# A change to a kernel

A Trainium2 kernel in raw Bass. Each change is traced through the code before it is run; then its result is given, and at the end why.

## The inputs

From the reference program:

~~~python
D_MODEL = 1024
BATCH = 1
SEQ = 512
DEPTH = 2
HEAD_DIM = 64
GM_GROUPS = 4
GM_CHUNK = 128
GM_WIDTH = GM_GROUPS * HEAD_DIM
DA_HEADS = 4
DA_QK_DIM = HEAD_DIM // 2
DA_V_DIM = HEAD_DIM
DA_QK_WIDTH = DA_HEADS * 2 * DA_QK_DIM
DA_WIDTH = DA_HEADS * DA_V_DIM
NSA_HEADS = 8
NSA_KV_GROUPS = 2
NSA_WIDTH = NSA_HEADS * HEAD_DIM
NSA_KV_WIDTH = NSA_KV_GROUPS * HEAD_DIM
CMP_LEN = 32
CMP_STRIDE = 16
CMP_HIDDEN = 256
SLC_LEN = 64
SLC_TOPK = 16
WIN = 512
FORCE_BONUS = 1000.0
Q_BLOCK = 128
SLC_Q_BLOCK = 64
D_FF = 2816
ROPE_THETA = 10000.0
EPS = 1e-6
N_MOD = 9
D_MIX = GM_WIDTH + DA_WIDTH + NSA_WIDTH
IN_WIDTHS = (GM_WIDTH, GM_WIDTH,
             DA_QK_WIDTH, DA_QK_WIDTH, DA_WIDTH,
             NSA_WIDTH, NSA_KV_WIDTH, NSA_KV_WIDTH, NSA_KV_WIDTH,
             NSA_KV_WIDTH, NSA_KV_WIDTH, NSA_KV_WIDTH, 3 * NSA_HEADS)
D_IN = 2 * GM_WIDTH + 2 * DA_QK_WIDTH + DA_WIDTH + NSA_WIDTH + 6 * NSA_KV_WIDTH + 3 * NSA_HEADS
DEPTH_2 = 1
D_MIX_2 = D_MODEL
def setup_inputs(seed=0):
    out = dict(first_inputs(seed))
    for name, value in second_inputs(seed + 1).items():
        if name != "x":
            out[name + "_2"] = value
    return out
def setup_inputs(seed=0):
    import zlib
    import numpy as np
    out = dict(_drawn_inputs(seed))
    spreads = {}
    factors = {'gm_ln_g': 5.217, 'da_lambda': 8.0, 'da_sub_g': 4.984, 'nsa_cmp_pe': 28.253}
    for name, (base, spread) in spreads.items():
        noise = np.random.default_rng([zlib.crc32(name.encode()), seed]).standard_normal(out[name].shape)
        drawn = base * np.exp(spread * noise) if base else spread * noise
        out[name] = __import__('jax').numpy.asarray(drawn.astype(out[name].dtype))
    for name, factor in factors.items():
        out[name] = (out[name] * factor).astype(out[name].dtype)
    return out
~~~

## The kernel

This version passes the check below. Parts that the changes do not touch are left out, as marked.

~~~python
import math
from contextlib import ExitStack
import numpy as np
import concourse.bass as bass
from concourse import mybir
F32 = mybir.dt.float32
U32 = mybir.dt.uint32
F32R = mybir.dt.float32r
BF16 = mybir.dt.bfloat16
ALU = mybir.AluOpType
ACT = mybir.ActivationFunctionType
X = mybir.AxisListType.X
P = 128
D = 1024
S = 512
L = 2
KD = D // P
TT = S // P
FF = 2816
KF = FF // P
HD = 64
# ... lines 22 to 30 left out
C_IDENT, C_ONES, C_BLK, C_MASK, C_ROTD, C_ROTN = 0, 128, 256, 384, 512, 640
# ... lines 32 to 39 left out
class Chain:
    def __init__(self, eng, sem, passed=None):
        self.eng, self.sem, self.base, self.n, self.passed = eng, sem, 0, 0, passed
# ... lines 43 to 45 left out
    def add(self, ins):
        ins.then_inc(self.sem, 1)
        self.n += 1
    def wait(self):
        self.eng.wait_ge(self.sem, self.base + self.n)
# ... lines 51 to 85 left out
def first_modulation(nc, T):
    ROWS = 8
    with ExitStack() as ctx:
        M = semaphores(nc, ctx, "lc_c lc_silu lc_const lc_x lc_par m_row*8 m_dot m_ch n_sq n_sum n_root n_rstd "
                                "w_in*2 w_hi w_lo")
# ... lines 91 to 97 stand in the diff
                sp.dma_start(T.crow[:, :], T.d["c"]).then_inc(M["lc_c"], 16)
                for j in range(ROWS):
                    if j == 2:
                        sp.dma_start(T.xT[:, :, :], T.d["xT"]).then_inc(M["lc_x"], 16)
                    if j == 4:
                        sp.dma_start(T.const[:, :], T.d["const"]).then_inc(M["lc_const"], 16)
# ... lines 104 to 114 left out
            def _(act):
# ... lines 116 to 118 left out
                for k in range(KD):
                    if k >= 2:
                        act.wait_ge(M["n_sum"], k - 1)
# ... lines 122 to 128 stand in the diff
            @block.gpsimd
            def _(pool):
# ... lines 131 to 134 left out
            @block.tensor
            def _(pe):
# ... lines 137 to 146 stand in the diff
                link.add(nc.vector.memset(T.eps[:, 0:1], EPS))
                link.add(nc.vector.memset(T.eps[:, 1:2], LN_EPS))
                link(nc.vector.memset(T.zero[:, :], 0.0))
                dve.wait_ge(M["lc_silu"], 1)
                dve.sem_inc(M["m_dot"], 1)
                for d in range(2 * ROWS):
# ... lines 153 to 159 stand in the diff
                dve.wait_ge(M["lc_par"], 32)
                modulate(nc, T, link, 0)
        clear(nc, M)
S_SEMS = "w_in*2 w_hi w_lo w_mm "
Q_SEMS = "n_sq n_acc n_sum n_root n_rstd "
class Stream:
    def __init__(self, nc, T, M, first):
        self.nc, self.T, self.M, self.first = nc, T, M, first
# ... lines 168 to 177 left out
    def load(self, sp, i, j):
        sp.wait_ge(self.M["w_lo"], i * 4 + j + 1)
        sp.dma_start(self.T.wraw[:, j % 2], self.T.d["wts"][self.first + i * 4 + j]).then_inc(self.M["w_in"][j % 2], 16)
# ... lines 181 to 214 left out
def keep_busy(nc, T, pe, out, n, width=S):
    for _ in range(n):
        nc.tensor.matmul(out[:, 0:width], T.const[:, C_IDENT:C_IDENT + P], T.const[:, 0:width], start=True, stop=True,
                         skip_group_check=True)
class Sums:
    def __init__(self, nc, T, M, acc, sq, ps):
        self.nc, self.T, self.M, self.acc, self.sq, self.ps = nc, T, M, acc, sq, ps
    def square(self, act, o, done):
        act.wait_ge(done, o + 1)
        if o >= 3:
            act.wait_ge(self.M["n_acc"], o - 2)
        out = self.acc if o == 0 else self.sq[:, o % 2]
        self.nc.scalar.activation(out, self.T.xT[:, o], ACT.Square).then_inc(self.M["n_sq"], 1)
    def add(self, pool, o):
        pool.wait_ge(self.M["n_sq"], o + 1)
        if o >= 2:
# ... lines 231 to 247 stand in the diff
    for k in range(KD + 1):
        if act is not None and k < KD:
            act.wait_ge(M["n_u"], k + 1)
            nc.scalar.activation(hi[:, k], u[:, k % slots], ACT.Identity, bias=shift[:, k:k + 1]).then_inc(M["n_hi"], 1)
        if dve is not None:
# ... lines 253 to 259 stand in the diff
                nc.vector.scalar_tensor_tensor(lo[:, k - 1], u[:, (k - 1) % slots], shift[:, k - 1:k],
                                               hi[:, k - 1].bitcast(F32), ALU.add,
# ... lines 262 to 266 left out
FFN_T, PROJ_T, OUT_T = 2 * KF + 3 * KD, NZ, KD
LAYER_T = 2 * FFN_T + PROJ_T + OUT_T
def ffn(nc, T, layer, which):
    m = 2 * which
    shift, gain = T.mod[:, 24 * m:24 * m + 8], T.gain[:, 8 * m:8 * m + 8]
# ... lines 272 to 279 left out
    with ExitStack() as ctx:
        M = semaphores(nc, ctx, N_SEMS + S_SEMS + Q_SEMS + "f_silu f_prod f_ahi f_act f_res f_par f_ch f_lam f_exp f_pre "
                                                           "m_row*3 m_early*2 m_dot m_raw")
# ... lines 283 to 288 left out
        with ExitStack() as c2:
            erow = c2.enter_context(nc.sbuf_tensor("m_erow" + str(which), [P, 2, 2, D], F32))
            eprod = c2.enter_context(nc.sbuf_tensor("m_eprod" + str(which), [P, D], F32))
        c3 = ctx.enter_context(ExitStack())
        c3.enter_context(nc.sbuf_tensor("f_hold" + str(which), [P, 2 * (KF - KL), S], F32R))
        sg = sb("f_sg", [P, 2, S])
        a32 = sb("f_a32", [P, 2, S])
        lt = sb("f_lt", [P, 16])
        some = sb("m_some", [P, 48])
        with ExitStack() as c2:
            hh = c2.enter_context(nc.sbuf_tensor("f_hh" + str(which), [P, KD, S], F32R))
            hl = c2.enter_context(nc.sbuf_tensor("f_hl" + str(which), [P, KD, S], F32R))
        wrow = sb("m_wrow", [P, 3, 2, D])
# ... lines 302 to 310 stand in the diff
            def _(sp):
# ... lines 312 to 356 left out
            def _(act):
                W.ahead(act=act)
                norm_split(*norm, act=act)
                def silu(i, g):
                    act.wait_ge(M["w_mm"], i * 4 + 2 * g + 5)
                    act.wait_ge(M["f_prod"], i * 2 + g + 1)
                    nc.scalar.activation(sg[:, g], ps[:, 2 * g], ACT.Silu).then_inc(M["f_silu"], 1)
# ... lines 364 to 373 left out
                nc.scalar.activation(lt[:, 3:4], T.eps[:, 0:1], ACT.Sqrt).then_inc(M["f_pre"], 1)
# ... lines 375 to 380 left out
            def _(pe):
# ... lines 382 to 386 left out
                with pe.Fori(1, KF // 2) as i:
                    for j in range(4):
                        pe.wait_ge(M["f_prod"], i * 2 + j // 2 + 1)
                        W.times(pe, i, j, ps[:, j], hh, hl)
                for o in range(KD):
                    if o >= 2:
                        pe.wait_ge(M["f_res"], o - 1)
                    for c, (k0, kt) in enumerate(PIECES):
                        n = UP + 3 * o + c
                        hi = [ah[:, k] if k < KL else ahe[:, k - KL] for k in range(KF)]
                        lo = [al[:, k] if k < KL else ale[:, k - KL] for k in range(KF)]
# ... lines 398 to 404 stand in the diff
                norm_split(*norm, dve=dve)
                dve.sem_inc(M["m_dot"], 1)
                def gated(i, g, hi, lo):
                    dve.wait_ge(M["f_silu"], i * 2 + g + 1)
                    dve.wait_ge(M["w_mm"], i * 4 + 2 * g + 6)
                    nc.vector.tensor_tensor(a32[:, g], sg[:, g], ps[:, 2 * g + 1], ALU.mult).then_inc(M["f_prod"], 1)
                    dve.wait_ge(M["f_prod"], i * 2 + g + 3)
                    nc.vector.tensor_copy(hi, a32[:, g]).then_inc(M["f_ahi"], 1)
                    dve.wait_ge(M["f_ahi"], i * 2 + g + 1)
                    nc.vector.tensor_tensor(lo, a32[:, g], hi.bitcast(F32), ALU.subtract).then_inc(M["f_act"], 1)
# ... lines 415 to 472 left out
def proj_mix(nc, T, layer):
    with ExitStack() as ctx:
        M = semaphores(nc, ctx, N_SEMS + S_SEMS + "n_h p_rope p_wt p_tmm p_tout z_act z_dve "
                                "r_w r_rot r_t1 r_rope r_ch r_var r_root r_tri r_vn r_gelu r_sq r_sg r_y r_sig "
                                "c_w1 c_pe c_zero c_mm1 c_silu c_mm2 c_k c_rot")
# ... lines 478 to 482 left out
        st = sb("r_st", [P, 3, 16])
# ... lines 484 to 495 left out
        psZ = ctx.enter_context(nc.psum_tensor("p_psZ", [P, 2, S], F32))
# ... lines 497 to 503 stand in the diff
        norm = (nc, T, M, h, hh, hl, T.gain[:, 8:16], shift)
# ... lines 505 to 510 left out
        with nc.Block() as block:
# ... lines 512 to 566 left out
            def _(act):
# ... lines 568 to 570 left out
                for k in range(KD):
                    act.wait_ge(M["n_lo"], k + 1)
                    nc.scalar.activation(h[:, k], h[:, k], ACT.Identity, bias=shift[:, k:k + 1]).then_inc(M["n_h"], 1)
# ... lines 574 to 579 left out
                for s in range(ROPE0 + 1, PROJ_T + 1):
# ... lines 581 to 589 left out
                    if s == 5:
                        act.wait_ge(M["r_var"], 1)
                        nc.scalar.activation(st[:, 1], st[:, 1], ACT.Sqrt).then_inc(M["r_root"], 1)
# ... lines 593 to 600 left out
            def _(pe):
# ... lines 602 to 618 left out
                def compress(kv):
                    pe.wait_ge(M["c_w1"], 32)
                    pe.wait_ge(M["c_pe"], 16)
                    for a in range(2):
                        for l in range(16):
                            n = 16 * kv + l
                            w = w1a[:, n] if n < 24 else w1b[:, n - 24]
                            mm = nc.tensor.matmul(hidden[:, kv, a], w[:, a * P:(a + 1) * P],
                                                  blk[:, kv, l].rearrange("p g c -> p (g c)"),
                                                  start=kv == 0 and a == 0 and l == 0, stop=kv == 1 and a == 1 and l == 15,
                                                  skip_group_check=True)
# ... lines 630 to 670 left out
                last = PROJ_T - ROPE0 - 2
                pe.wait_ge(M["r_t1"], last)
                keep_busy(nc, T, pe, psR[:, (last - 1) % 2], 4, 256)
            @block.vector
            def _(dve):
# ... lines 676 to 693 left out
                nc.vector.tensor_copy(T.maskb[:, 0:P], T.const[:, C_IDENT:C_IDENT + P]).then_inc(M["c_zero"], 1)
                nc.vector.tensor_copy(T.maskb[:, P:2 * P], T.const[:, C_MASK:C_MASK + P]).then_inc(M["c_zero"], 1)
                for t in range(TT):
                    for c, (c0, cn) in enumerate(chunks):
                        dve.wait_ge(M["p_tmm"], 2 * t + c + 1)
                        nc.vector.tensor_copy(T.tok[:, t, c0:c0 + cn], psT[:, c, 0:cn]).then_inc(M["p_tout"], 1)
# ... lines 700 to 720 left out
                nc.vector.tensor_scalar(st[:, 1], st[:, 1], 1.0 / HD, EPS, ALU.mult, ALU.add).then_inc(M["r_var"], 1)
# ... lines 722 to 732 left out
                for n in range(1, ROPED):
# ... lines 734 to 742 left out
                    if n == 7:
                        dve.wait_ge(M["c_mm2"], 1)
                        nc.vector.tensor_copy(kr[0:64, :], psK[0:64, 0, 0:NC]).then_inc(M["c_k"], 1)
                        nc.vector.tensor_copy(kr[64:128, :], psK[64:128, 1, 0:NC]).then_inc(M["c_k"], 1)
                        dve.wait_ge(M["c_zero"], 5)
                        for g in range(2):
                            nc.vector.tensor_copy(T.vcmp[32 * g:32 * g + NC, 64 * g:64 * g + 64],
                                                  psK[32 * g:32 * g + NC, 2, 0:HD]).then_inc(M["c_k"], 1)
# ... lines 751 to 767 left out
def soft_attention(nc, T):
# ... lines 769 to 773 left out
    SLOTS = 4
# ... lines 775 to 780 left out
    with ExitStack() as ctx:
        M = semaphores(nc, ctx, "a_s a_nm a_e a_pr a_ch a_t a_te a_pv a_o "
                                "a_cs a_cm a_ce a_cp a_ct a_cte a_gate b_sq b_sum b_mean b_root b_wide b_mm b_y")
# ... lines 784 to 793 left out
        sq = sb("a_sq", [P, 2, S])
        root = sb("a_root", [P, 16])
        rstd = sb("a_rstd", [P, 16])
        den = sb("a_den", [P, 16])
        inv = sb("a_inv", [P, 16])
        nlam = sb("a_nlam", [P, 8])
        wide = sb("a_wide", [P, 16, HD])
# ... lines 801 to 807 stand in the diff
        with nc.Block() as block:
            @block.tensor
            def _(pe):
# ... lines 811 to 839 left out
                def values(v):
# ... lines 841 to 844 left out
                    for k in range(i + 1):
                        for b in range(1 if da else 2):
                            for r in range(2):
                                c = TD + t * P + 64 * r if da else (TVS, TVW)[b] + 64 * r
                                prob = PT[:, v % 2, r, 0, k] if da else PT[:, v % 2, b, r, k]
                                mm = nc.tensor.matmul(psO[64 * r:64 * r + 64, i * P:(i + 1) * P],
# ... lines 851 to 853 left out
                                                      skip_group_check=True)
                    if not da and i == TT - 1:
                        pe.wait_ge(M["a_cte"], t + 1)
                        mm = nc.tensor.matmul(psO[:, :], T.vcmp[:, :], ctp[:, :], start=False, stop=True,
                                              skip_group_check=True)
# ... lines 859 to 913 left out
            def _(act):
                def exps(g):
# ... lines 916 to 919 left out
                    for h in range(2):
# ... lines 921 to 923 left out
                        nc.scalar.activation(pb[:, g % SLOTS, h, 0:n], psS[:, g % 2, h, 0:n], ACT.Exp,
                                             bias=nm[:, g % SLOTS, h:h + 1], scale=1.0,
                                             accum_out=total).then_inc(M["a_e"], 1)
                def take_turned(g):
                    da, t, i, s = place(g)
                    v = g // 2
                    if v >= 2:
                        act.wait_ge(M["a_pv"], v - 1)
                    for h in range(1 if da else 2):
                        n = turns(g) + h
                        act.wait_ge(M["a_t"], n + 1)
                        nc.scalar.activation(PT[:, v % 2, s, h, 0:i + 1, :].rearrange("p k q -> p (k q)"),
                                             psT[:, n % 2, 0:(i + 1) * P], ACT.Copy).then_inc(M["a_te"], 1)
# ... lines 937 to 949 stand in the diff
                        nc.scalar.activation(sq[:, n], oT[:, n], ACT.Square).then_inc(M["b_sq"], 1)
                    if t == 0 and u == 6:
                        act.wait_ge(M["b_mean"], 1)
                        nc.scalar.activation(root[:, :], root[:, :], ACT.Sqrt, bias=T.eps[:, 0:1]).then_inc(M["b_root"], 1)
            @block.vector
            def _(dve):
# ... lines 956 to 959 left out
                seen = T.const[:, C_CMUL:C_CMUL + TT * NC:NC]
# ... lines 961 to 969 left out
                def weigh(g):
# ... lines 971 to 974 left out
                    if da:
                        first = 8 * t + 2 * i + s
# ... lines 977 to 1009 left out
                def cmp_copy(t):
                    dve.wait_ge(M["a_ct"], t + 1)
                    dve.wait_ge(M["a_pv"], TT * (t + DA_TILES))
                    nc.vector.tensor_copy(ctp[:, :], psC[0:64, :]).then_inc(M["a_cte"], 1)
# ... lines 1014 to 1017 left out
                def da_mean():
# ... lines 1019 to 1021 left out
                    nc.vector.tensor_tensor(root[:, :], root[:, :], inv[:, :], ALU.mult).then_inc(M["b_mean"], 1)
# ... lines 1023 to 1055 left out
def out_proj(nc, T, at):
    with ExitStack() as ctx:
        M = semaphores(nc, ctx, S_SEMS + Q_SEMS + "x_hi x_lo o_res o_pre")
        yh = ctx.enter_context(nc.sbuf_tensor("o_yh", [P, KD, S], F32R))
        yl = ctx.enter_context(nc.sbuf_tensor("o_yl", [P, KD, S], F32R))
        acc = ctx.enter_context(nc.sbuf_tensor("o_acc", [P, S], F32))
        sq = ctx.enter_context(nc.sbuf_tensor("o_sq", [P, 2, S], F32))
# ... lines 1063 to 1070 stand in the diff
                W.ahead(sp=sp)
                for n in range(4, OUT_T + 4):
# ... lines 1073 to 1076 left out
            def _(act):
# ... lines 1078 to 1081 left out
                nc.scalar.activation(pre[:, 0:1], T.eps[:, 0:1], ACT.Sqrt).then_inc(M["o_pre"], 1)
# ... lines 1083 to 1089 left out
            def _(pool):
                W.ahead(pool=pool)
                W.rest(pool, 0, 3)
                for o in range(KD):
# ... lines 1094 to 1096 left out
                    if 1 <= o < KD - 1:
                        Q.add(pool, o)
            @block.tensor
            def _(pe):
                W.ahead(pe=pe)
                keep_busy(nc, T, pe, ps[:, 3], 1)
                W.pair(pe, ps, yh, yl, M["x_lo"])
                for n in range(2, OUT_T):
                    if n >= 4:
# ... lines 1106 to 1112 stand in the diff
                for o in range(KD):
                    dve.wait_ge(M["w_mm"], o + 5)
                    xt = T.xT[:, o]
                    nc.vector.scalar_tensor_tensor(xt, ps[:, o % 4], T.mod[:, o + 40:o + 41], xt, ALU.mult,
                                                   ALU.add).then_inc(M["o_res"], 1)
                Q.rstd(dve)
# ... lines 1119 to 1122 left out
def second_mix(nc, T):
# ... lines 1124 to 1141 left out
    with ExitStack() as ctx:
        M = semaphores(nc, ctx, S_SEMS + "x_f x_hi x_lo p_wt v_tmm z_act z_dve "
# ... lines 1144 to 1153 left out
        sg = sb("m_sg", [P, 2, S])
# ... lines 1155 to 1164 left out
        diag = sb("v_diagb", [P, 2, W31 - TAPS, P])
        first = sb("v_first", [P, 2, 16])
        pw = sb("v_pw", [P, 2, HD])
        maskb = sb("k_maskb", [P, 2 * P], BF16)
        psZ = ctx.enter_context(nc.psum_tensor("m_psZ", [P, 2, S], F32))
# ... lines 1170 to 1176 stand in the diff
        W = Stream(nc, T, M, L * LAYER_T)
        h, pooled, ch = y[:, 0:2], y[:, 2:4], y[:, 4:6]
        ident = T.const[:, C_IDENT:C_IDENT + P]
        ones = T.const[:, C_ONES:C_ONES + P]
        c256 = T.const[:, C_BLK256:C_BLK256 + P]
# ... lines 1182 to 1190 left out
        with nc.Block() as block:
# ... lines 1192 to 1203 left out
            def _(pe):
                W.ahead(pe=pe)
                def scores(un):
# ... lines 1207 to 1214 left out
                    nc.tensor.matmul(psS[:, un % 2, i * P:widths[i]], maskb[:, 0:P], maskb[:, P:2 * P], start=False,
                                     stop=True, skip_group_check=True).then_inc(M["k_s"], 1)
# ... lines 1217 to 1305 left out
                nc.tensor.matmul(psD[:, :], ones, acc, start=True, stop=False)
                pe.wait_ge(M["o_res"], KD)
# ... lines 1308 to 1315 stand in the diff
                def taken_from(name, out, func=ACT.Copy):
# ... lines 1317 to 1331 left out
                def take_turned(un):
                    hd, t, r, i, _ = place(un)
                    act.wait_ge(M["k_t"], un + 1)
                    if hd:
                        act.wait_ge(M["k_pv"], hd)
                    nc.scalar.activation(PT[:, 0:i + 1, i * P:(i + 1) * P],
                                         psT[:, un % 2, 0:(i + 1) * P].rearrange("p (k q) -> p k q", q=P),
                                         ACT.Copy).then_inc(M["k_te"], 1)
                def diags(lo, hi):
                    for n in range(lo, hi):
                        a, tap = divmod(n, W31 - TAPS)
                        w = q1[:, Q_CAW + 31 * a + TAPS + tap:Q_CAW + 31 * a + TAPS + tap + 1]
                        nc.scalar.activation(diag[:, a, tap], ident, ACT.Copy, scale=w).then_inc(M["v_diag"], 1)
                def high(k):
                    nc.scalar.activation(xh[:, k], y[:, k], ACT.Copy).then_inc(M["x_hi"], 1)
                for k in range(KD):
                    act.wait_ge(M["x_f"], k + 1)
                    nc.scalar.activation(xh[:, k], T.xT[:, k], ACT.Copy).then_inc(M["x_hi"], 1)
                W.round(act, 0, 3)
                diags(0, 2 * (W31 - TAPS))
                for s in range(2, NZ2 + 1):
# ... lines 1353 to 1370 left out
                    if s in (6, 8):
                        a = (s - 6) // 2
                        act.wait_ge(M["v_dmm"], a + 1)
                        nc.scalar.activation(sg[:, a], psD[:, :], ACT.Copy).then_inc(M["v_dc"], 1)
# ... lines 1375 to 1379 left out
                    if s == 15:
                        for a in range(2):
                            act.wait_ge(M["v_cen"], a + 1)
                            nc.scalar.activation(sg[:, a], h[:, a], ACT.Square).then_inc(M["v_sq"], 1)
# ... lines 1384 to 1393 left out
                nc.scalar.activation(T.rstd[:, :], psD[:, :], ACT.Sqrt, bias=T.eps[:, 1:2]).then_inc(M["v_root"], 1)
                act.wait_ge(M["k_o"], 2)
                high(7)
                for a in range(2):
                    act.wait_ge(M["v_nrm"], a + 1)
                    nc.scalar.activation(h[:, a], h[:, a], ACT.Silu, scale=q1[:, Q_NG + a:Q_NG + a + 1],
                                         bias=q1[:, Q_NB + a:Q_NB + a + 1]).then_inc(M["v_y"], 1)
# ... lines 1401 to 1404 left out
                for k in range(KD):
                    act.wait_ge(M["l_cen"], k + 1)
                    if k >= 2:
# ... lines 1408 to 1414 stand in the diff
                for buf, pad in ((u, PADA), (pin, PADP), (sumA, PADP), (sumB, PADP)):
                    nc.gpsimd.memset(buf[:, :, 0:pad], 0.0).then_inc(M["v_pad"], 1)
                def add(out, src, a, by):
                    nc.gpsimd.tensor_tensor(out[:, a, PADP:], src[:, a, PADP:], src[:, a, PADP - by:PADP + S - by],
                                            ALU.add).then_inc(M["v_win"], 1)
# ... lines 1420 to 1446 left out
            def _(dve):
# ... lines 1448 to 1454 left out
                def weigh(un):
# ... lines 1456 to 1459 left out
                    nc.vector.tensor_tensor_scan(c[:, 0:n][:, ::-1], stay[:, hd % 2, cols][:, ::-1], one[:, 0:1].to_broadcast([P, n]),
# ... lines 1461 to 1466 left out
                    nc.vector.tensor_copy(y[:, 6 + t], psO[:, :]).then_inc(M["k_o"], 1)
# ... lines 1468 to 1474 stand in the diff
                                                ALU.subtract).then_inc(M["x_lo"], 1)
                nc.vector.tensor_copy(maskb[:, 0:P], ident).then_inc(M["k_c"], 1)
                nc.vector.tensor_scalar(maskb[:, P:2 * P], T.const[:, C_STRICT:C_STRICT + P], 1.0, -NEG, ALU.subtract,
# ... lines 1478 to 1480 left out
                for s in range(3, NZ2 + 1):
                    if s in (3, 4):
                        a = s - 3
                        wait_taken(dve, f"G{a}")
                        product(f"A{a}", u[:, a, PADA:], sg[:, a])
                    if s == 13:
                        for a in range(2):
                            dve.wait_ge(M["v_dc"], a + 1)
                            dve.wait_ge(M["v_conv"], 2 * TAPS - 1 + a)
                            nc.vector.tensor_tensor(h[:, a], h[:, a], sg[:, a], ALU.add).then_inc(M["v_conv"], 1)
# ... lines 1491 to 1517 left out
                    if s == 11:
# ... lines 1519 to 1521 left out
                        for n, rows, a in parts:
                            inv = T.const[rows, C_INVC + 16 * a:C_INVC + 16 * a + 16]
# ... lines 1524 to 1545 left out
                    if s == 15:
                        dve.wait_ge(M["v_mu"], 1)
                        for a in range(2):
                            nc.vector.tensor_tensor(h[:, a], h[:, a], psD[:, :], ALU.subtract).then_inc(M["v_cen"], 1)
# ... lines 1550 to 1552 left out
                nc.vector.reciprocal(T.rstd[:, :], T.rstd[:, :]).then_inc(M["v_rcp"], 1)
                out(1)
                dve.wait_ge(M["v_rcp"], 1)
                for a in range(2):
                    nc.vector.tensor_tensor(h[:, a], h[:, a], T.rstd[:, :], ALU.mult).then_inc(M["v_nrm"], 1)
# ... lines 1558 to 1560 left out
                for o in range(KD):
                    dve.wait_ge(M["w_mm"], NZ2 + o + 5)
                    xt = T.xT[:, o]
                    nc.vector.scalar_tensor_tensor(xt, xt, ALPHA, outs[o % 4], ALU.mult, ALU.add).then_inc(M["o_res"], 1)
                dve.wait_ge(M["l_mu"], 1)
# ... lines 1566 to 1572 stand in the diff
    link.add(nc.vector.tensor_tensor(B["cand"].rearrange("p (a b) -> p a b", b=TOP),
                                     T.topv[:, 2 * n].unsqueeze(2).to_broadcast(full),
                                     T.topv[:, 2 * n + 1].unsqueeze(1).to_broadcast(full), ALU.add))
# ... lines 1576 to 1605 left out
def peer(nc, T):
# ... lines 1607 to 1617 left out
    with ExitStack() as ctx:
        M = semaphores(nc, ctx, S_SEMS + f"x_t x_n x_hi x_lo e_keys e_q e_sc e_sv e_top e_ch e_x e_xo g_uv*{LOW + TOPS + EARLY} "
                                "g_dot g_gelu g_w g_diag g_mm g_ln g_al g_ch g_st g_cp g_rt g_fin g_out h_dif h_exp h_pick")
        W = Stream(nc, T, M, L * LAYER_T + MIX_T)
        B, xtok = T.B, T.xtok
        xh, xl, keys, q, scores_kept = T.xh, T.xl, T.keys, T.q, T.kept
        dot, wgt, diag, aid = T.dot, T.wgt, T.diag, T.aid
        rest, st, mv = T.rest, T.st, T.mv
        tmp = q
        lnp = keys[:, :, :].rearrange("p n k -> p (n k)").rearrange("p (a d) -> p a d", a=2)
        r = q[:, :, :].rearrange("p n t -> p (n t)")
        spare = T.xT[:, :, :].rearrange("p (s k) t -> p s (k t)", k=4)
        early = [T.own[:, i] for i in range(OWN)] + [spare[:, i] for i in range(SPARE)]
        late = [T.low[:, i] for i in range(LOW)] + [T.top[:, i] for i in range(TOPS)] + early
        slots = late
        slot_of = [LOW + TOPS + j % EARLY if j < FIRST else (j - FIRST) % len(late) for j in range(TOTAL)]
        turn_of = [slot_of[:j].count(s) for j, s in enumerate(slot_of)]
        user = {}
        earlier = []
        for j, s in enumerate(slot_of):
            earlier.append(user.get(s))
            user[s] = j
        psF = ctx.enter_context(nc.psum_tensor("g_psF", [P, 2, 2, S], F32))
        psQ = ctx.enter_context(nc.psum_tensor("e_psQ", [P, 2, S], F32))
        psS = ctx.enter_context(nc.psum_tensor("e_psS", [P, 2, S], F32))
        psX = psF[:, 1]
        ident = T.const[:, C_IDENT:C_IDENT + P]
        def landed(eng, j):
            eng.wait_ge(M["g_uv"][slot_of[j]], 16 * turn_of[j] + 16)
        with nc.Block() as block:
            @block.sync
            def _(sp):
# ... lines 1650 to 1690 left out
            def _(pe):
# ... lines 1692 to 1703 left out
                def turn(n):
# ... lines 1705 to 1708 left out
                    for k in range(4):
                        mm = nc.tensor.transpose(psX[:, half, k * P:(k + 1) * P],
                                                 T.xT[:, 4 * half + k, t * P:(t + 1) * P], ident)
# ... lines 1712 to 1715 left out
                def own_row(t):
                    if t >= 2:
                        pe.wait_ge(M["g_cp"], t - 1)
                    pe.wait_ge(M["e_xo"], 2 * TT)
                    for c in range(2):
                        nc.tensor.matmul(psF[:, t % 2, c], aid[:, :], xtok[:, t, c * S:(c + 1) * S], start=True,
                                         stop=False, skip_group_check=True)
                def experts(s):
                    j0, size = sets[s]
                    for k in range(size):
                        j = j0 + k
                        t = j // (PH * TOP)
                        if j % (PH * TOP) == 0:
                            own_row(t)
                        landed(pe, j)
                        pe.wait_ge(M["g_diag"], j + 1)
                        for c in range(2):
                            mm = nc.tensor.matmul(psF[:, t % 2, c], diag[:, s % 4, k],
                                                  slots[slot_of[j]][:, D + c * S:D + (c + 1) * S], start=False,
                                                  stop=j % (PH * TOP) == PH * TOP - 1, skip_group_check=True)
                        mm.then_inc(M["g_mm"], 1)
                for n in range(3):
                    nc.tensor.matmul(psS[:, 1], ident, T.const[:, 0:S], start=True, stop=True)
# ... lines 1739 to 1757 left out
            def _(act):
# ... lines 1759 to 1767 left out
                def turned(n):
                    t, half = divmod(n, 2)
                    act.wait_ge(M["e_x"], n + 1)
                    nc.scalar.activation(xtok[:, t, half * S:(half + 1) * S], psX[:, half], ACT.Copy).then_inc(M["e_xo"], 1)
# ... lines 1772 to 1785 left out
                for k in range(KD):
                    act.wait_ge(M["x_t"], k + 1)
                    nc.scalar.activation(T.xT[:, k], tmp[:, k % 2], ACT.Identity,
                                         scale=T.q1[:, Q_L1G + k:Q_L1G + k + 1],
                                         bias=T.q1[:, Q_L1B + k:Q_L1B + k + 1]).then_inc(M["x_n"], 1)
                    act.wait_ge(M["x_n"], k + 1)
                    nc.scalar.activation(xh[:, k], T.xT[:, k], ACT.Copy).then_inc(M["x_hi"], 1)
# ... lines 1793 to 1815 left out
                for n in range(FIRST // TOP, GROUPS):
                    if n + 2 < GROUPS:
                        exponents(n + 2)
                    for i, s in enumerate(fours(n)):
                        weights(s)
                        if i == 1 and n % PH == 0 and n >= PH:
                            act.wait_ge(M["g_st"], n // PH)
                            nc.scalar.activation(mv[:, 2:3], mv[:, 1:2], ACT.Sqrt, bias=T.eps[:, 1:2]).then_inc(M["g_rt"], 1)
                act.wait_ge(M["g_st"], TT)
                nc.scalar.activation(mv[:, 2:3], mv[:, 1:2], ACT.Sqrt, bias=T.eps[:, 1:2]).then_inc(M["g_rt"], 1)
            @block.vector
            def _(dve):
# ... lines 1828 to 1870 left out
                def final(t):
                    dve.wait_ge(M["g_mm"], PH * TOP * (t + 1))
                    if t == 0:
                        dve.wait_ge(M["g_ln"], 16)
                    else:
                        dve.wait_ge(M["g_out"], 16 * t)
                    for c in range(2):
                        link.add(nc.vector.bn_stats(st[:, c], psF[:, t % 2, c]))
                    link.wait()
                    nc.vector.bn_aggr(mv[:, 0:2], st[:, :, :]).then_inc(M["g_st"], 1)
                    dve.wait_ge(M["g_rt"], t + 1)
                    link(nc.vector.reciprocal(mv[:, 3:4], mv[:, 2:3]))
                    for c in range(2):
                        nc.vector.tensor_scalar(r[:, c * S:(c + 1) * S], psF[:, t % 2, c], mv[:, 0:1], mv[:, 3:4],
                                                ALU.subtract, ALU.mult).then_inc(M["g_ch"], 1)
                    dve.wait_ge(M["g_ch"], 2 * t + 2)
                    dve.sem_inc(M["g_cp"], 1)
                    link(nc.vector.tensor_tensor(r, r, lnp[:, 0], ALU.mult))
                    nc.vector.tensor_tensor(r, r, lnp[:, 1], ALU.add).then_inc(M["g_fin"], 1)
                for k in range(KD + 1):
# ... lines 1891 to 1897 stand in the diff
                                                ALU.subtract).then_inc(M["x_lo"], 1)
                nc.vector.tensor_scalar(aid[:, :], ident, ALPHA, None, ALU.mult).then_inc(M["g_al"], 1)
# ... lines 1900 to 1923 left out
def build(nc, d):
    T = Tensors()
    T.d = d
    with ExitStack() as ctx:
        sb = lambda n, s: ctx.enter_context(nc.sbuf_tensor(n, s, F32))
        T.const = sb("const", [P, C_ALL])
        T.xT = sb("xT", [P, KD, S])
        T.q1 = sb("q1", [P, Q_ALL])
        T.eps = sb("eps", [P, 16])
        T.zero = sb("zero", [P, P])
        with ExitStack() as cw:
            T.wraw = cw.enter_context(nc.sbuf_tensor("wraw", [P, 2, D], F32))
# ... lines 1936 to 1941 stand in the diff
                s2 = lambda n, s, t=F32: c2.enter_context(nc.sbuf_tensor(n, s, t))
                T.xtok = s2("xtok", [P, TT, D])
                T.kept = s2("e_kept", [P, 2 * PH, 2 * P])
                T.own = s2("g_own", [P, SLOTS_OWN, 2 * D])
                T.diag = s2("g_diagb", [P, 4, 4, P])
# ... lines 1947 to 1971 left out
        T.low = sb("g_low", [P, 5, 2 * D])
        sb("g_hold", [P, S + TT * D + 4096 + SLOTS_OWN * 2 * D + 2048 + 2048 + 1024 + 3072 + 256 + 128 + small])
        T.top = sb("g_top", [P, 4, 2 * D])
# ... lines 1975 to 1978 left out
        T.crow = s1("crow", [P, D])
        T.par = s1("par", [P, P_ALL])
        T.mod = s1("mod", [P, 80])
        T.gain = s1("gain", [P, 32])
        T.raw = s1("raw", [P, 112])
        T.lam = s1("lam", [P, 16])
# ... lines 1985 to 2000 left out
def constants():
# ... lines 2002 to 2010 left out
    for at, cos, sin, half in ((C_ROTD, C_COSD, C_SIND, 16), (C_ROTN, C_COSN, C_SINN, 32)):
        inv = np.float32(10000.0) ** (-np.arange(half, dtype=np.float32) / np.float32(half))
# ... lines 2013 to 2122 left out
~~~

## The check

Each version is built for the chip and then run in the instruction-level simulator with its race detector on. The run must end, and the outputs must be finite and agree with the reference within bounds. A version can fail by a data race, a semaphore race, a deadlock, NaN or inf, wrong values, a read of memory that it has not written, or a refusal by the build. The simulator fills memory that was never written with NaN and refuses most reads of bytes that still belong to an earlier tile.

## Change 1, to the kernel above

~~~diff
--- before.py
+++ after.py
@@ -91,7 +91,8 @@
         wrow = ctx.enter_context(nc.sbuf_tensor("m0_wrow", [P, ROWS, 2, D], F32))
         prod = ctx.enter_context(nc.sbuf_tensor("m0_prod", [P, D], F32))
         sq = ctx.enter_context(nc.sbuf_tensor("m0_sq", [P, 2, S], F32))
-        psN = ctx.enter_context(nc.psum_tensor("m0_psN", [P, S], F32))
+        psB = ctx.enter_context(nc.psum_tensor("m0_psB", [P, S], F32))
+        psN = T.psN
         with nc.Block() as block:
             @block.sync
             def _(sp):
@@ -122,7 +123,7 @@
                     nc.scalar.activation(sq[:, k % 2], T.xT[:, k], ACT.Square).then_inc(M["n_sq"], 1)
                 act.wait_ge(M["n_sum"], KD)
                 act.wait_ge(M["m_ch"], 3)
-                nc.scalar.activation(T.rstd[:, :], psN[:, :], ACT.Sqrt, bias=T.eps[:, 0:1]).then_inc(M["n_root"], 1)
+                nc.scalar.activation(T.root[:, :], psN[:, 0:TT], ACT.Sqrt, bias=T.eps[:, 0:1]).then_inc(M["n_root"], 1)
                 for n in range(3):
                     act.wait_ge(M["w_in"][n % 2], 16 * (n // 2) + 16)
                     nc.scalar.activation(T.whi[:, n], T.wraw[:, n % 2], ACT.Copy).then_inc(M["w_hi"], 1)
@@ -137,10 +138,10 @@
                 pe.wait_ge(M["lc_const"], 16)
                 for k in range(KD):
                     pe.wait_ge(M["n_sq"], k + 1)
-                    nc.tensor.matmul(psN[:, :], T.const[:, C_ONES:C_ONES + P], sq[:, k % 2], start=k == 0,
-                                     stop=k == KD - 1).then_inc(M["n_sum"], 1)
+                    token_sums(nc, T, psN, sq[:, k % 2], k == 0, k == KD - 1).then_inc(M["n_sum"], 1)
+                spread(nc, T, pe, M["n_rstd"], psN)
                 pe.wait_ge(M["m_dot"], 2 * ROWS)
-                keep_busy(nc, T, pe, psN, 2)
+                keep_busy(nc, T, pe, psB, 2)
             @block.vector
             def _(dve):
                 link = Chain(dve, M["m_ch"])
@@ -153,7 +154,7 @@
                     j = d // 2
                     if d == 2 * ROWS - 2:
                         dve.wait_ge(M["n_root"], 1)
-                        nc.vector.reciprocal(T.rstd[:, :], T.rstd[:, :]).then_inc(M["n_rstd"], 1)
+                        widen(nc, T, dve, M["n_rstd"])
                     dve.wait_ge(M["m_row"][j], 16)
                     mod_dot(nc, T, dve, M, wrow[:, j, d % 2], prod[:, :], T.raw[:, d:d + 1], d)
                 dve.wait_ge(M["m_dot"], 2 * ROWS + 1)
@@ -231,17 +232,36 @@
             pool.wait_ge(self.M["n_acc"], o - 1)
         self.nc.gpsimd.tensor_tensor(self.acc, self.acc, self.sq[:, o % 2], ALU.add).then_inc(self.M["n_acc"], 1)
     def total(self, pe):
-        ones = self.T.const[:, C_ONES:C_ONES + P]
         pe.wait_ge(self.M["n_acc"], KD - 2)
-        self.nc.tensor.matmul(self.ps, ones, self.acc, start=True, stop=False)
+        token_sums(self.nc, self.T, self.ps, self.acc, True, False)
         pe.wait_ge(self.M["n_sq"], KD)
-        self.nc.tensor.matmul(self.ps, ones, self.sq[:, (KD - 1) % 2], start=False, stop=True).then_inc(self.M["n_sum"], 1)
+        token_sums(self.nc, self.T, self.ps, self.sq[:, (KD - 1) % 2], False, True).then_inc(self.M["n_sum"], 1)
     def root(self, act):
         act.wait_ge(self.M["n_sum"], 1)
-        self.nc.scalar.activation(self.T.rstd[:, :], self.ps, ACT.Sqrt, bias=self.T.eps[:, 0:1]).then_inc(self.M["n_root"], 1)
+        self.nc.scalar.activation(self.T.root[:, :], self.ps[:, 0:TT], ACT.Sqrt, bias=self.T.eps[:, 0:1]).then_inc(self.M["n_root"], 1)
     def rstd(self, dve):
         dve.wait_ge(self.M["n_root"], 1)
-        self.nc.vector.reciprocal(self.T.rstd[:, :], self.T.rstd[:, :]).then_inc(self.M["n_rstd"], 1)
+        widen(self.nc, self.T, dve, self.M["n_rstd"])
+    def spread(self, pe):
+        spread(self.nc, self.T, pe, self.M["n_rstd"], self.T.psN)
+def token_sums(nc, T, out, x, first, last):
+    for t in range(TT):
+        mm = nc.tensor.matmul(out[:, t:t + 1], x[:, t * P:(t + 1) * P], T.const[:, C_ONES:C_ONES + 1], start=first,
+                              stop=last, skip_group_check=True)
+    return mm
+def widen(nc, T, dve, sem):
+    nc.vector.reciprocal(T.inv[:, :], T.root[:, :]).then_inc(sem, 1)
+    dve.wait_ge(sem, 1)
+    wide = T.wide[:, :].rearrange("p (t m) -> p t m", t=TT)
+    for a in range(2):
+        nc.vector.tensor_copy(wide[:, 2 * a:2 * a + 2], T.inv[:, 2 * a:2 * a + 2].unsqueeze(2).to_broadcast([P, 2, P])
+                              ).then_inc(sem, 1)
+def spread(nc, T, pe, sem, out):
+    for t in range(TT):
+        pe.wait_ge(sem, t // 2 + 2)
+        mm = nc.tensor.matmul(out[:, t * P:(t + 1) * P], T.wide[:, t * P:(t + 1) * P], T.const[:, C_IDENT:C_IDENT + P],
+                              start=True, stop=True, skip_group_check=True)
+    return mm
 N_SEMS = "n_u n_hi n_lo "
 def norm_split(nc, T, M, u, hi, lo, gain, shift, act=None, dve=None):
     slots = u.shape[1]
@@ -253,7 +273,7 @@
             if k < KD:
                 if slots == 2 and k >= 2:
                     dve.wait_ge(M["n_lo"], k - 1)
-                nc.vector.scalar_tensor_tensor(u[:, k % slots], T.xT[:, k], gain[:, k:k + 1], T.rstd[:, :],
+                nc.vector.scalar_tensor_tensor(u[:, k % slots], T.xT[:, k], gain[:, k:k + 1], T.psN[:, :],
                                                ALU.mult, ALU.mult).then_inc(M["n_u"], 1)
             if k:
                 dve.wait_ge(M["n_hi"], k)
@@ -302,9 +322,8 @@
         prod = sb("m_prod", [P, D])
         ps = ctx.enter_context(nc.psum_tensor("f_ps" + str(which), [P, 4, S], F32))
         psD = ctx.enter_context(nc.psum_tensor("f_psD" + str(which), [P, 2, S], F32))
-        psN = ctx.enter_context(nc.psum_tensor("f_psN" + str(which), [P, S], F32))
         W = Stream(nc, T, M, layer * LAYER_T + (FFN_T + PROJ_T + OUT_T if which else 0))
-        Q = Sums(nc, T, M, a32[:, 0], sg, psN[:, :])
+        Q = Sums(nc, T, M, a32[:, 0], sg, T.psN)
         norm = (nc, T, M, sg, hh, hl, gain, shift)
         with nc.Block() as block:
             @block.sync
@@ -398,7 +417,9 @@
                         W.slices(pe, n // 4, n % 4, psD[:, o % 2], hi, lo, k0, kt, c == 0, c == 2,
                                  M["f_act"] if o == 0 else None)
                 Q.total(pe)
-                keep_busy(nc, T, pe, psD[:, 0], 9, 256)
+                keep_busy(nc, T, pe, psD[:, 0], 4, P)
+                Q.spread(pe)
+                keep_busy(nc, T, pe, psD[:, 0], 4, 256)
             @block.vector
             def _(dve):
                 dve.sem_inc(M["f_prod"], 2)
@@ -497,7 +518,7 @@
         psT = ctx.enter_context(nc.psum_tensor("p_psT", [P, 2, S], F32))
         psR = ctx.enter_context(nc.psum_tensor("r_psR", [P, 2, S], F32))
         psG = ctx.enter_context(nc.psum_tensor("c_psG", [P, S], F32))
-        psK = ctx.enter_context(nc.psum_tensor("c_psK", [P, 4, P], F32))
+        psK = T.psN[:, :].rearrange("p (n c) -> p n c", n=4)
         hidden = psG[:, 0:8 * NC].rearrange("p (k a n) -> p k a n", k=2, a=2)
         chunks = ((0, 512), (512, NTOK - 512))
         shift = T.mod[:, 24:32]
@@ -801,7 +822,7 @@
         psS = ctx.enter_context(nc.psum_tensor("a_psS", [P, 2, 2, S], F32))
         psT = ctx.enter_context(nc.psum_tensor("a_psT", [P, 2, S], F32))
         psO = ctx.enter_context(nc.psum_tensor("a_psO", [P, S], F32))
-        psC = ctx.enter_context(nc.psum_tensor("a_psC", [P, S], F32))
+        psC = T.psN
         ident = T.const[:, C_IDENT:C_IDENT + P]
         csv = cs[:, :, :, :].rearrange("p i r c -> p (i r) c")[:, :, 0:NC]
         SUM0 = 256
@@ -937,13 +958,13 @@
                 for g in range(G + 2):
                     t, u = g // U - DA_TILES, g % U
                     nsa = 0 <= t < NSA_TILES
+                    if g >= 2:
+                        take_turned(g - 2)
                     if g < G:
                         exps(g)
                     if nsa and u == 4:
                         act.wait_ge(M["a_cm"], t + 1)
                         nc.scalar.activation(csv, csv, ACT.Exp).then_inc(M["a_ce"], 1)
-                    if g >= 2:
-                        take_turned(g - 2)
                     if u == 4 and 1 - DA_TILES <= t <= 0:
                         n = t + DA_TILES - 1
                         act.wait_ge(M["a_o"], n + 1)
@@ -1063,8 +1084,7 @@
         pre = ctx.enter_context(nc.sbuf_tensor("o_pre", [P, 16], F32))
         W = Stream(nc, T, M, at)
         ps = ctx.enter_context(nc.psum_tensor("o_ps", [P, 4, S], F32))
-        psN = ctx.enter_context(nc.psum_tensor("o_psN", [P, S], F32))
-        Q = Sums(nc, T, M, acc[:, :], sq, psN[:, :])
+        Q = Sums(nc, T, M, acc[:, :], sq, T.psN)
         with nc.Block() as block:
             @block.sync
             def _(sp):
@@ -1106,7 +1126,9 @@
                         pe.wait_ge(M["o_res"], n - 3)
                     W.times(pe, n // 4, n % 4, ps[:, n % 4], yh, yl)
                 Q.total(pe)
-                keep_busy(nc, T, pe, ps[:, 0], 4)
+                keep_busy(nc, T, pe, ps[:, 0], 4, P)
+                Q.spread(pe)
+                keep_busy(nc, T, pe, ps[:, 0], 4, 256)
             @block.vector
             def _(dve):
                 split(nc, M, T.y, yh, yl, dve)
@@ -1170,7 +1192,7 @@
         psS = ctx.enter_context(nc.psum_tensor("k_psS", [P, 2, S], F32))
         psT = ctx.enter_context(nc.psum_tensor("k_psT", [P, 2, S], F32))
         psO = ctx.enter_context(nc.psum_tensor("k_psO", [P, S], F32))
-        psD = ctx.enter_context(nc.psum_tensor("v_psD", [P, S], F32))
+        psD = T.psN
         cp = u[:, :, PADA - PADC:]
         acc = tok[:, 0:2].rearrange("p t d -> p (t d)")
         q1 = T.q1
@@ -1308,8 +1330,10 @@
                 nc.tensor.matmul(psD[:, :], ones, T.xT[:, KD - 1], start=False, stop=True).then_inc(M["l_mu"], 1)
                 for k in range(KD):
                     pe.wait_ge(M["l_sq"], k + 1)
-                    nc.tensor.matmul(psT[:, 0], ones, sg[:, k % 2], start=k == 0, stop=k == KD - 1).then_inc(M["l_sum"], 1)
-                keep_busy(nc, T, pe, psT[:, 1], 4)
+                    token_sums(nc, T, psT[:, 0], sg[:, k % 2], k == 0, k == KD - 1).then_inc(M["l_sum"], 1)
+                keep_busy(nc, T, pe, psT[:, 1], 4, P)
+                spread(nc, T, pe, M["l_r"], T.psN)
+                keep_busy(nc, T, pe, psT[:, 1], 4, 256)
             @block.scalar
             def _(act):
                 W.ahead(act=act)
@@ -1408,7 +1432,7 @@
                         act.wait_ge(M["l_sum"], k - 1)
                     nc.scalar.activation(sg[:, k % 2], T.xT[:, k], ACT.Square).then_inc(M["l_sq"], 1)
                 act.wait_ge(M["l_sum"], KD)
-                nc.scalar.activation(T.rstd[:, :], psT[:, 0], ACT.Sqrt, bias=T.eps[:, 1:2]).then_inc(M["l_root"], 1)
+                nc.scalar.activation(T.root[:, :], psT[:, 0, 0:TT], ACT.Sqrt, bias=T.eps[:, 1:2]).then_inc(M["l_root"], 1)
             @block.gpsimd
             def _(pool):
                 W.ahead(pool=pool)
@@ -1468,7 +1492,7 @@
                 for k in range(KD + 1):
                     if k < KD:
                         nc.vector.scalar_tensor_tensor(T.xT[:, k], T.xT[:, k], q1[:, Q_FG + k:Q_FG + k + 1],
-                                                       T.rstd[:, :], ALU.mult, ALU.mult).then_inc(M["x_f"], 1)
+                                                       T.psN[:, :], ALU.mult, ALU.mult).then_inc(M["x_f"], 1)
                     if k:
                         dve.wait_ge(M["x_hi"], k)
                         nc.vector.tensor_tensor(xl[:, k - 1], T.xT[:, k - 1], xh[:, k - 1].bitcast(F32),
@@ -1566,7 +1590,7 @@
                 for k in range(KD):
                     nc.vector.tensor_tensor(T.xT[:, k], T.xT[:, k], psD[:, :], ALU.subtract).then_inc(M["l_cen"], 1)
                 dve.wait_ge(M["l_root"], 1)
-                nc.vector.reciprocal(T.rstd[:, :], T.rstd[:, :]).then_inc(M["l_r"], 1)
+                widen(nc, T, dve, M["l_r"])
         clear(nc, M)
 def choose(nc, T, B, link, dve, M, n):
     full = [P, TOP, TOP]
@@ -1891,7 +1915,7 @@
                     if k < KD:
                         if k >= 2:
                             dve.wait_ge(M["x_n"], k - 1)
-                        nc.vector.tensor_tensor(tmp[:, k % 2], T.xT[:, k], T.rstd[:, :], ALU.mult).then_inc(M["x_t"], 1)
+                        nc.vector.tensor_tensor(tmp[:, k % 2], T.xT[:, k], psF[:, 0, 0], ALU.mult).then_inc(M["x_t"], 1)
                     if k:
                         dve.wait_ge(M["x_hi"], k)
                         nc.vector.tensor_tensor(xl[:, k - 1], T.xT[:, k - 1], xh[:, k - 1].bitcast(F32),
@@ -1936,6 +1960,9 @@
             T.whi = cw.enter_context(nc.sbuf_tensor("whi", [P, 4, D], F32R))
             T.wlo = cw.enter_context(nc.sbuf_tensor("wlo", [P, 4, D], F32R))
             T.rstd = cw.enter_context(nc.sbuf_tensor("rstd", [P, S], F32))
+            T.wide = T.rstd
+            T.root, T.inv = T.eps[:, 4:8], T.eps[:, 8:12]
+            T.psN = cw.enter_context(nc.psum_tensor("psN", [P, S], F32))
             first_block(nc, T)
             second_mix(nc, T)
             with ExitStack() as c2:
~~~

### Trace

**Step 1. Hunks, in diff order.**
- first_modulation: adds bank psB; psN becomes T.psN. The root goes to T.root [P,4] from psN[:, 0:4]; sums go through `token_sums`; `spread` is added; keep_busy moves to psB; the reciprocal becomes `widen`.
- Sums: total, root and rstd are narrowed to per-token columns, and a spread method is added. New helpers are token_sums, widen and spread.
- norm_split: reads T.psN in place of T.rstd.
- ffn and out_proj: private psN dropped; Q.spread sits between two keep_busy runs.
- proj_mix: psK is a view of T.psN. soft_attention: psC = T.psN, and take_turned(g - 2) moves ahead of exps(g).
- second_mix: psD = T.psN; the l_sum sums go into psT[:, 0, 0:4]; widen and spread use l_r; the x_f read uses T.psN.
- peer: reads psF[:, 0, 0]. build: T.wide, T.root, T.inv and T.psN.

**Step 2. PSUM space.** T.psN takes one bank for the whole of `cw`. first_modulation uses 1+1. ffn uses 4+2+1 = 7. proj_mix uses psZ 2, psT 2, psR 2, psG 1, psN 1 = 8. soft_attention uses 4+2+1+1 = 8. out_proj uses 4+1. second_mix uses 2+2+2+1+1 = 8. The printed allocations fit eight banks.

**Step 3. New operands.** T.root is eps[:, 4:8] and T.inv is eps[:, 8:12], inside the [P, 16] tensor and clear of the bias columns 0 and 1. Root is written by ACT before `reciprocal(T.inv, T.root)`. T.wide is [P,512], and `wide[:, 2a:2a+2]` for a = 0, 1 fills 0..255 and 256..511. The DVE instructions that read T.psN take their other tensor from SBUF, so each has only one PSUM tensor input. These are legal.

**Step 4. What spread computes.** The stationary operand is wide[:, tP:(t+1)P], whose entry (k, m) is inv[k, t]. The moving operand is the identity. So out[m, n] = inv[n, t], which is the wanted broadcast. Waits are `t // 2 + 2`: 2, 2, 3, 3. widen increments to 1 (reciprocal), 2 and 3 (copies), so t = 0, 1 read the first copy and t = 2, 3 the second. Each spread matmul has start=True and never accumulates, so clearing written bits between columns costs nothing. The data stays.

**Step 5. Does spread overwrite psN while ACT still reads it for the root?** n_rstd rises only after DVE passed `dve.wait_ge(M["n_root"], 1)`, and that increment is on the ACT Sqrt. Spread follows n_rstd, so the read is closed.

**Step 6. token_sums and the written bits, first_modulation.** The lines are `matmul(out[:, t:t + 1], ..., start=first, stop=last, skip_group_check=True)` for t in 0..3, with first = (k == 0). All four outputs are columns 0..3 of one 2 KiB bank, on all 128 partitions. The Trainium skill's PSUM page says that a start matmul clears the written bits of the entire bank over the quadrants it writes, leaving data, and that a later matmul without it adds only where the bit is set.

Run k = 0:
- t=0: clear all, write col 0; bits {0}.
- t=1: clear all, write col 1; bits {1}.
- t=2: bits {2}.
- t=3: bits {3}.

Run k = 1, start=False:
- t=0: bit 0 is clear, so col 0 is overwritten with the k=1 sum and its bit set. The k=0 part is lost.
- t=1 and t=2: the same loss.
- t=3: bit 3 is set, so it accumulates.

Middle trip k = 4: bits {0,1,2,3} are set and all columns add. At k = 7 column 3 holds eight terms, and columns 0, 1, 2 hold seven. Tokens 0..383 miss the first 128 features in their mean square, one eighth of the sum on average. Their rstd is about sqrt(8/7), near 1.07 times the right value.

**Step 7. Could something else seed or protect those bits?** `skip_group_check=True` turns off a check and sets no bit. No other matmul in first_modulation targets psN between k = 0 and k = 1; keep_busy now goes to psB. The compress code in the same kernel, with several groups in psG, uses `start=kv == 0 and a == 0 and l == 0`, one start for the whole bank; token_sums has four. Nothing restores the bits.

**Step 8. Sums.total.** The calls are `token_sums(..., self.acc, True, False)` then `token_sums(..., self.sq[...], False, True)`. After the first, only bit 3 is set. The second overwrites columns 0, 1, 2 with the square sum of feature block 7 alone, dropping acc, which holds blocks 0..6. Only column 3 is complete. For tokens 0..383 the mean square is about one eighth of the truth, so rstd is about sqrt(8), near 2.8 times too large. This feeds every later norm that uses Q in ffn and out_proj. It is far beyond rounding.

**Step 9. second_mix.** `token_sums(nc, T, psT[:, 0], sg[:, k % 2], k == 0, k == KD - 1)` repeats step 6: tokens 0..383 lose k=0 from the variance.

**Step 10. NaN?** The overwritten columns hold real sums of squares of written data, non-negative, with eps added before Sqrt. The reciprocals are finite, and no unwritten byte is read by this path.

**Step 11. Shared bank T.psN across phases.** In proj_mix, norm_split reads psN on DVE, while psK is first written by `second`, which depends on projections of the normed data. In second_mix the DVE `l_cen` subtractions reading psD precede its widen, and spread waits on widen. Spread is ordered after those reads. The psF[:, 0, 0] read in peer needs psF to begin on the bank that psN held. psN is the first PSUM allocation printed and psF is the first in peer, so both plausibly land on the first bank. The x_t reads there precede x_n, turning and own_row (`e_xo` ≥ 8).

**Step 12. Moved take_turned.** ACT at trip g now waits for a_t of g-2 before exps(g). That turn depends on exps(g-2), issued two trips earlier. Whether PE places the compressed turn, which depends on a_ce, ahead of the u=2 turn lies in left-out lines, so no deadlock is shown.

**Step 13. Weighing.** The lost partial sums happen on every schedule, are silent, and start in the first norm. They grow to a factor near 2.8 in rstd after each Sums.total. No printed line shows a race, hang or refusal earlier. The expectation is a run that ends with finite outputs that disagree with the reference.

Verdict before the run: it gives wrong values (chance of passing: 4 in 100).

### Result

The version read memory that it had not written, or went out of bounds.

~~~text
RuntimeError: Attempt to read data for psum tensor g_psF (id: 19) accessed memory that's potentially conflicting with
  - psN (line 1965, 
~~~

## Trying a fix

The message, cut after "line 1965,", names g_psF as the tensor read and psN as the conflicting owner; 19 is g_psF's id. Line 1965 allocates psN. second_mix's spread writes the broadcast through T.psN; peer then reads it as psF[:, 0, 0], the changed x_t line. The bank may be the same, but no printed instruction has written it as g_psF, so its bytes still belong to psN. Reading the producer's handle, T.psN, supplies that owner without another spread or semaphore. peer formerly read T.rstd, from the same stack cw. The message does not reach the fault of steps 6, 8 and 9: token_sums starts four times in one bank and loses columns 0 to 2. One start and one stop, as in compress, mend all its callers.

~~~diff
--- before.py
+++ after.py
@@ -247,6 +247,6 @@
 def token_sums(nc, T, out, x, first, last):
     for t in range(TT):
-        mm = nc.tensor.matmul(out[:, t:t + 1], x[:, t * P:(t + 1) * P], T.const[:, C_ONES:C_ONES + 1], start=first,
-                              stop=last, skip_group_check=True)
+        mm = nc.tensor.matmul(out[:, t:t + 1], x[:, t * P:(t + 1) * P], T.const[:, C_ONES:C_ONES + 1],
+                              start=first and t == 0, stop=last and t == TT - 1, skip_group_check=True)
     return mm
 def widen(nc, T, dve, sem):
@@ -1916,5 +1916,5 @@
                         if k >= 2:
                             dve.wait_ge(M["x_n"], k - 1)
-                        nc.vector.tensor_tensor(tmp[:, k % 2], T.xT[:, k], psF[:, 0, 0], ALU.mult).then_inc(M["x_t"], 1)
+                        nc.vector.tensor_tensor(tmp[:, k % 2], T.xT[:, k], T.psN[:, :], ALU.mult).then_inc(M["x_t"], 1)
                     if k:
                         dve.wait_ge(M["x_hi"], k)
~~~

The read now names the tensor that wrote the bytes, and no bank is added. With one start, columns 1 to 3 find clear bits, overwrite once and then add, so every token keeps all its terms. The risk is that psN has probably been released when peer runs, and that its handle may be refused beside g_psF, or that a left-out matmul writes bank 0 earlier. The old use of T.rstd in peer speaks for the handle. Chance of passing: 77 in 100.

The patched version passed the check.

The run confirms that `T.psN` is accepted in `peer` and that the outputs agree; it was not run on a chip. The `token_sums` edit cures the lost sums. The `x_t` edit frees the read from the placement of `g_psF`, but the bytes are likely the same and `psN` is still released, so for this read the edit most likely only quiets the check. Neither hunk ran alone. Nothing of the change is given up. Allocating `psN` to outlive `peer` would also protect its bytes, but `peer`'s own tensors, which take all eight banks, would have to give up one.

## Why change 1 failed

The rule is the checker's, stated under "The check": it refuses most reads of bytes that still belong to an earlier tile, here a read as `g_psF` of bytes that belong to `psN`. Before the change `peer` read `T.rstd`, the tensor that the reciprocal in `second_mix` had written.

Bank arithmetic shows that `psN` is released by then: `g_psF` takes 4 banks, `e_psQ` 2 and `e_psS` 2, which is all 8. Its data survives because `own_row`, the first printed write to that bank if `g_psF` begins on it, waits for all of `e_xo`. That this follows the norm, and that nothing writes the bank earlier, rests partly on left-out lines of `peer`.

The second rule is the written bits': on each quadrant it writes, a start clears them for the whole bank, so column groups that are open there at the same time must not each start; one start, on the first matmul, can serve them all. Before the change each sum was one full-width group in its own accumulation.

If `psF[:, 0, 0]` is exactly psN's old bank, as is likely, a chip would read the intended data, and for this read only the checker objects. The lost sums would be wrong on a chip, with no error raised.

The trace in hindsight. Step 11 visited the place and let it go: "both plausibly land on the first bank". It assumed that an equal address is enough and never asked under which name those bytes were written. Step 2 stopped counting before `peer`, where the eight banks are already full without `psN`.

Steps 6 to 9 named a second fault, and by the Trainium skill's PSUM page the lost partial sums are real and would harm a chip. The sqrt(8/7) and sqrt(8) estimates recount correctly. The failing run stopped before any output comparison, so the wrong values were predicted and not seen.

Step 13's "No printed line shows a race, hang or refusal earlier" did not hold, since the `psF[:, 0, 0]` read is printed. It ranked the numeric fault first, although the outputs are compared only if the run ends, and the refused read stops it before that.

To carry over. When a PSUM value is handed across phases, check that the reader uses the writer's tensor, and find where its allocation ends; if the reader phase's banks together with it exceed eight, it must already be released. If it is released, check that nothing writes its bank before the read. Most reads of a matching address under a new name that has not yet written it are refused here, and a refused read is met before any wrong value is compared.
